# A change to a kernel

A Trainium2 kernel in Tile. Each change is traced through the code before it is run; then its result is given, and at the end why.

## The inputs

From the reference program:

~~~python
D_MODEL = 1024
BATCH = 1
SEQ = 512
DEPTH = 1
GRID_W = 64
CTX_LEN = 256
ATT_HEADS = 8
ATT_KV_HEADS = 2
ATT_GROUP = ATT_HEADS // ATT_KV_HEADS
ATT_HEAD_DIM = 64
ATT_WIDTH = ATT_HEADS * ATT_HEAD_DIM
ATT_KV_WIDTH = ATT_KV_HEADS * ATT_HEAD_DIM
WINDOW = 128
BLOCK = 128
ROPE_BASE = 10000.0
HG_WIDTH = D_MODEL // 2
HG_EXPAND = 128
HG_HEADS = HG_WIDTH // HG_EXPAND
CHUNK = 64
D_FF = 2816
N_MOD = 9
IN_WIDTH = ATT_WIDTH + 2 * ATT_KV_WIDTH + 5 * HG_WIDTH + 2 * D_MODEL
EPS = 1e-6
NEG_INF = -1e30
kernel_name = 'hybrid_dit_gqa_hgrn2_macaron'
_drawn_inputs = setup_inputs
def setup_inputs(seed: int = 0) -> dict:
    key = jax.random.key(seed)
    ks = jax.random.split(key, 20)
    f32 = jnp.float32
    def nrm(k, shape, scale):
        return jax.random.normal(k, shape, f32) * scale
    D = D_MODEL
    return {
        'x': nrm(ks[0], (BATCH, SEQ, D), 1.0),
        'c': nrm(ks[1], (BATCH, D), 1.0),
        'ctx': nrm(ks[2], (BATCH, CTX_LEN, D), 1.0),
        'c_ctx': nrm(ks[3], (D,), 1.0),
        'w_ada': nrm(ks[4], (DEPTH, D, N_MOD * D), 0.5 * D ** -0.5),
        'b_ada': nrm(ks[5], (DEPTH, N_MOD * D), 0.02),
        'norm_pre': 1.0 + nrm(ks[6], (DEPTH, 3, D), 0.02),
        'norm_post': 1.0 + nrm(ks[7], (DEPTH, 3, D), 0.02),
        'ffn1_w_in': nrm(ks[8], (DEPTH, D, 2 * D_FF), D ** -0.5),
        'ffn1_w_out': nrm(ks[9], (DEPTH, D_FF, D), D_FF ** -0.5),
        'ffn2_w_in': nrm(ks[10], (DEPTH, D, 2 * D_FF), D ** -0.5),
        'ffn2_w_out': nrm(ks[11], (DEPTH, D_FF, D), D_FF ** -0.5),
        'mix_w_in': nrm(ks[12], (DEPTH, D, IN_WIDTH), D ** -0.5),
        'attn_sink': nrm(ks[13], (DEPTH, ATT_HEADS), 0.5),
        'hgrn_lb_fwd': nrm(ks[14], (DEPTH + 1, HG_WIDTH), 0.5),
        'hgrn_lb_bwd': nrm(ks[15], (DEPTH + 1, HG_WIDTH), 0.5),
        'hgrn_norm': 1.0 + nrm(ks[16], (DEPTH, HG_WIDTH), 0.02),
        'w_o_attn': nrm(ks[17], (DEPTH, ATT_WIDTH, D), ATT_WIDTH ** -0.5),
        'w_o_hgrn': nrm(ks[18], (DEPTH, HG_WIDTH, D), HG_WIDTH ** -0.5),
        'w_out': nrm(ks[19], (DEPTH, D, D), D ** -0.5),
    }
def setup_inputs(seed=0):
    import zlib
    import numpy as np
    out = dict(_drawn_inputs(seed))
    spreads = {}
    factors = {'norm_pre': 5.931,
     'norm_post': 7.179,
     'attn_sink': 8.0,
     'hgrn_lb_fwd': 7.203,
     'hgrn_lb_bwd': 7.337,
     'hgrn_norm': 8.0}
    for name, (base, spread) in spreads.items():
        noise = np.random.default_rng([zlib.crc32(name.encode()), seed]).standard_normal(out[name].shape)
        drawn = base * np.exp(spread * noise) if base else spread * noise
        out[name] = __import__('jax').numpy.asarray(drawn.astype(out[name].dtype))
    for name, factor in factors.items():
        out[name] = (out[name] * factor).astype(out[name].dtype)
    return out
~~~

## The kernel

This version passes the check below. Parts that the changes do not touch are left out, as marked.

~~~python
from contextlib import ExitStack
import numpy as np
import concourse.bass as bass
import concourse.tile as tile
from concourse import mybir
from concourse.ap import AP
from concourse._compat import with_exitstack
F32 = mybir.dt.float32
F32R = mybir.dt.float32r
AF = mybir.ActivationFunctionType
ALU = mybir.AluOpType
AX = mybir.AxisListType
P = 128
D = 1024
KD = D // P
T = 512
L = 256
TA = T + L
NX = T // P
NT = TA // P
FF = 2816
NF = FF // P
EPS = 1e-6
HG = 512
NH = 4
HW_LEVELS = (1, 2, 4, 8, 16)
C_AQ, C_AK, C_AV, C_HQ, C_HF, C_HB, C_HI, C_HG, C_GA, C_GH = (
    0, 512, 640, 768, 1280, 1792, 2304, 2816, 3328, 4352)
R_B, R_PRE, R_LBF, R_LBB, R_C, R_CC = 0, 72, 96, 104, 112, 120
def view(ap, off, dims):
    return AP(ap.tensor, ap.offset + off, [ap.ap[0]] + [list(d) for d in dims])
@with_exitstack
def kernel_body(ctx: ExitStack, tc: tile.TileContext, i, out, dbg=None, stage=9):
    nc = tc.nc
    dbg = dbg or {}
    core = ctx.enter_context(tc.tile_pool(name="core", bufs=1))
    psum = ctx.enter_context(tc.tile_pool(name="psum", bufs=1, space=bass.MemoryType.PSUM))
# ... lines 38 to 41 left out
    def ps(tag="mm", shape=(P, 512)):
        return psum.tile(list(shape), F32, tag=tag, name=nm(tag), bufs=4)
    def ct(shape, tag, dt=F32, bufs=1, pool=None):
        return (pool or core).tile(list(shape), dt, tag=tag, name=nm(tag), bufs=bufs)
    def f32(ap):
        return ap.bitcast(F32)
    def split(hi, lo, src):
        nc.scalar.copy(hi, src)
        nc.vector.tensor_tensor(out=lo, in0=src, in1=f32(hi), op=ALU.subtract)
    ident = ct([P, P], "ident")
    nc.sync.dma_start(ident, i["ident"])
    ones = ct([P, P], "ones")
    nc.vector.memset(ones, 1.0)
# ... lines 55 to 57 left out
    st = start.enter_context(tc.tile_pool(name="st", bufs=1, reuse_waits="tile"))
# ... lines 59 to 68 left out
    pv = ps("aux")
    nc.tensor.transpose(pv[:, :P], rows, ident)
    vec = ct([P, P], "vec")
    nc.vector.tensor_copy(vec, pv[:, :P])
    cs = ct([P, 2, KD], "cs")
    nc.scalar.activation(cs.rearrange("p a b -> p (a b)"), vec[:, R_C:R_C + 16], AF.Silu)
    tok = [None] * NT
    for t in range(NT):
        tok[t] = ct([P, D], "tok", bufs=6)
    def load_tok(t):
        src = i["x"][0, t * P:(t + 1) * P, :] if t < NX else i["ctx"][0, (t - NX) * P:(t - NX + 1) * P, :]
        nc.sync.dma_start(tok[t], src)
    mcol = {}
    def make_cols(n, v, shift, scale):
        a = ct([P, KD], f"colA{n}{v}")
        b = ct([P, KD], f"colB{n}{v}")
        jb, js = 3 * n, 3 * n + 1
        nc.vector.tensor_tensor(out=b, in0=shift, in1=vec[:, R_B + jb * KD:R_B + (jb + 1) * KD], op=ALU.add)
        nc.vector.tensor_tensor(out=a, in0=scale, in1=vec[:, R_B + js * KD:R_B + (js + 1) * KD], op=ALU.add)
        nc.vector.scalar_tensor_tensor(out=a, in0=a, scalar=1.0, in1=vec[:, R_PRE + n * KD:R_PRE + (n + 1) * KD],
                                       op0=ALU.add, op1=ALU.mult)
        mcol[(n, v)] = (a, b)
    def start_mods():
        acc = [ps() for _ in range(4)]
        for k in range(KD):
            w = ct([P, 2 * D], "wa0", bufs=5, pool=st)
            nc.sync.dma_start(w, i["w_ada"][0, k * P:(k + 1) * P, 0:2 * D])
            for q in range(4):
                nc.tensor.matmul(acc[q][:2, :], lhsT=cs[:, :, k], rhs=w[:, q * 512:(q + 1) * 512],
                                 start=k == 0, stop=k == KD - 1)
            if k < NT:
                load_tok(k)
        row = ct([2, 2 * D], "mrow", pool=st)
        for q in range(4):
            if q % 2:
                nc.vector.tensor_copy(row[:, q * 512:(q + 1) * 512], acc[q][:2, :])
            else:
                nc.scalar.copy(row[:, q * 512:(q + 1) * 512], acc[q][:2, :])
        pt = ps("aux")
        for q in range(16):
            nc.tensor.transpose(pt[:, 2 * q:2 * q + 2], row[:, q * P:(q + 1) * P], ident[:2, :2])
        mt = ct([P, 2, KD, 2], "mt", pool=st)
        nc.vector.tensor_copy(mt.rearrange("p a b c -> p (a b c)"), pt[:, :32])
        for v in range(2):
            make_cols(0, v, mt[:, 0, :, v], mt[:, 1, :, v])
    start_mods()
    def rstd(z, n, scratch):
        ss = ct([P, 1], "ss", bufs=8)
        if isinstance(z, (list, tuple)):
            s2 = ct([P, 2], "ss2", bufs=4)
            for q, zz in enumerate(z):
                nc.scalar.activation(scratch[:, q * 512:(q + 1) * 512], zz, AF.Square, accum_out=s2[:, q:q + 1])
            nc.vector.tensor_tensor(out=ss, in0=s2[:, 0:1], in1=s2[:, 1:2], op=ALU.add)
        else:
            nc.scalar.activation(scratch, z, AF.Square, accum_out=ss)
        r = ct([P, 1], "rs", bufs=8)
        nc.gpsimd.tensor_scalar(ss, ss, float(n * EPS), None, ALU.add)
        nc.gpsimd.tensor_tensor(out=r, in0=ss, in1=mhalf, op=ALU.pow)
        return r
    def pre_xn(t, pool, bufs):
        xn = ct([P, D], "w4", bufs=bufs, pool=pool)
        r = rstd(tok[t], D, xn)
        nc.vector.tensor_scalar(xn, tok[t], r, float(D ** 0.5), ALU.mult, ALU.mult)
        return xn
    def make_hT(n, hh, hl, toks, xns, pool, act_every=2, tag="h32"):
        w = len(toks) * P
        c0 = toks[0] * P
        segs = []
        nx = sum(t < NX for t in toks) * P
        if nx:
            segs.append((0, nx, 0))
        if nx < w:
            segs.append((nx, w, 1))
        for k in range(KD):
            pt = ps("aux")
            for q, xn in enumerate(xns):
                nc.tensor.transpose(pt[:, q * P:(q + 1) * P], xn[:, k * P:(k + 1) * P], ident)
            h32 = ct([P, w], tag, bufs=2, pool=pool)
            for a, b, v in segs:
                ca, cb = mcol[(n, v)]
                hi = hh[:, k, c0 + a:c0 + b]
                nc.scalar.activation(hi, pt[:, a:b], AF.Identity, bias=cb[:, k:k + 1], scale=ca[:, k:k + 1])
                if k % act_every == 1:
                    nc.scalar.activation(h32[:, a:b], pt[:, a:b], AF.Identity, bias=cb[:, k:k + 1], scale=ca[:, k:k + 1])
                else:
                    nc.vector.tensor_scalar(h32[:, a:b], pt[:, a:b], ca[:, k:k + 1], cb[:, k:k + 1], ALU.mult, ALU.add)
            nc.vector.tensor_tensor(out=hl[:, k, c0:c0 + w], in0=h32[:, :w], in1=f32(hh[:, k, c0:c0 + w]), op=ALU.subtract)
    def load_w(src):
        w = ct([P, KD, P], "wraw", bufs=3)
        nc.sync.dma_start(w, src.rearrange("(k p) f -> p k f", p=P))
        return w
    def split_w(raw):
        hi = ct([P, KD, P], "wh", F32R, bufs=3)
        lo = ct([P, KD, P], "wl", F32R, bufs=3)
        split(hi, lo, raw)
        return hi, lo
    def mm3(outs, sh, sl, start, stop):
        for o, mh, ml in outs:
            nc.tensor.matmul(o, lhsT=sh, rhs=mh, start=start, stop=False)
            nc.tensor.matmul(o, lhsT=sh, rhs=ml, start=False, stop=False)
        for o, mh, ml in outs:
            nc.tensor.matmul(o, lhsT=sl, rhs=mh, start=False, stop=stop)
    def proj(w, hT, groups):
        wh, wl = w
        hh, hl = hT
        outs = [ps() for _ in groups]
        for k in range(KD):
            mm3([(o[:, :b - a], hh[:, k, a:b], hl[:, k, a:b]) for o, (a, b) in zip(outs, groups)],
                wh[:, k, :], wl[:, k, :], k == 0, k == KD - 1)
        return [o[:, :b - a] for o, (a, b) in zip(outs, groups)]
    def ffn(w_in, w_out, hT, groups, ntok, pool, pieces, yacc, last):
        gmax = max(b - a for a, b in groups)
        def in_tile(j):
            g = proj(split_w(load_w(w_in[:, j * P:(j + 1) * P])), hT, groups)
            u = proj(split_w(load_w(w_in[:, FF + j * P:FF + (j + 1) * P])), hT, groups)
            ah = ct([P, ntok * P], "acth", F32R, bufs=4, pool=pool)
            al = ct([P, ntok * P], "actl", F32R, bufs=4, pool=pool)
            for gp, up, (a, b) in zip(g, u, groups):
                s = ct([P, gmax], "sg", bufs=2, pool=pool)
                nc.scalar.activation(s[:, :b - a], gp, AF.Silu)
                m = ct([P, gmax], "am", bufs=2, pool=pool)
                nc.vector.tensor_tensor(out=m[:, :b - a], in0=s[:, :b - a], in1=up, op=ALU.mult)
                split(ah[:, a:b], al[:, a:b], m[:, :b - a])
            return ah, al
        def out_w(j):
            raw = ct([P, D], "w4", bufs=3, pool=pool)
            nc.sync.dma_start(raw, w_out[j * P:(j + 1) * P, :])
            hi = ct([P, D], "woh", F32R, bufs=3, pool=pool)
            lo = ct([P, D], "wol", F32R, bufs=3, pool=pool)
            split(hi, lo, raw)
            return hi, lo
        def out_phase(acts, ws, first, final):
            for t in range(ntok):
                o = [ps() for _ in range(2)]
                for q, ((ah, al), (wh, wl)) in enumerate(zip(acts, ws)):
                    mm3([(o[h], wh[:, h * 512:(h + 1) * 512], wl[:, h * 512:(h + 1) * 512]) for h in range(2)],
                        ah[:, t * P:(t + 1) * P], al[:, t * P:(t + 1) * P], q == 0, q == len(ws) - 1)
                if final:
                    last(t, o)
                    continue
                for h in range(2):
                    y = yacc[t][:, h * 512:(h + 1) * 512]
                    if first:
                        nc.scalar.copy(y, o[h])
                    else:
                        nc.vector.tensor_tensor(out=y, in0=y, in1=o[h], op=ALU.add)
        prev = None
        j = 0
        for n, size in enumerate(pieces):
            acts = []
            for q in range(size):
                acts.append(in_tile(j + q))
                if q == 0 and prev:
                    out_phase(*prev)
            ws = [out_w(j + q) for q in range(size)]
            prev = (acts, ws, n == 0, n == len(pieces) - 1)
            j += size
        out_phase(*prev)
    hh = ct([P, KD, TA], "hh", F32R)
    hl = ct([P, KD, TA], "hl", F32R)
    sets = ((0, 1, 2), (3, 4, 5))
    for s in sets:
        make_hT(0, hh, hl, s, [pre_xn(t, st, 3) for t in s], st)
    start.close()
    GROUPS = ((0, 384), (384, 768))
    PIECES = (1, 3, 3, 3, 3, 3, 3, 3)
    gg = {}
    with tc.tile_pool(name="f1", bufs=1, reuse_waits="tile") as f1:
        def mod_half(j, h, vs, f1):
            accs = [ct([P, 512], "macc", bufs=2, pool=f1) for _ in vs]
            for k in range(KD):
                w = ct([P, 512], "wa", bufs=3, pool=f1)
                nc.scalar.dma_start(w, i["w_ada"][0, k * P:(k + 1) * P, j * D + h * 512:j * D + (h + 1) * 512])
                for v, a in zip(vs, accs):
                    if k == 0:
                        nc.vector.tensor_scalar(a, w, cs[:, v, k:k + 1], None, ALU.mult)
                    else:
                        nc.vector.scalar_tensor_tensor(out=a, in0=w, scalar=cs[:, v, k:k + 1], in1=a,
                                                       op0=ALU.mult, op1=ALU.add)
            outs = []
            for v, a in zip(vs, accs):
                o = ps("aux")
                nc.tensor.matmul(o, lhsT=ones, rhs=a, start=True, stop=True)
                outs.append(o)
            return outs
        def mod_cols(n, vs, f1):
            cols = {(j, v): ct([P, KD], "mc", bufs=4, pool=f1) for j in range(2) for v in vs}
            for j in range(2):
                for h in range(2):
                    for v, o in zip(vs, mod_half(3 * n + j, h, vs, f1)):
                        m = ct([P, 512], "mx", bufs=2, pool=f1)
                        nc.vector.tensor_tensor(out=m.rearrange("p (a b) -> p a b", b=P),
                                                in0=o.rearrange("p (a b) -> p a b", b=P),
                                                in1=view(ident, 0, [(0, 4), (1, P)]), op=ALU.mult)
                        nc.vector.tensor_reduce(out=cols[j, v][:, h * 4:(h + 1) * 4],
                                                in_=m.rearrange("p (a b) -> p a b", b=P), axis=AX.X, op=ALU.add)
            for v in vs:
                make_cols(n, v, cols[0, v], cols[1, v])
        def mod_gate(n, vs, w, f1):
            j = 3 * n + 2
            for v in vs:
                gg[n, v] = ct([P, D], "gg", bufs=3)
            for h in range(2):
                cols = slice(h * 512, (h + 1) * 512)
                bb = ct([P, 512], "mx", bufs=2, pool=f1)
                b_ = i["b_ada"]
                nc.scalar.dma_start(bb, AP(b_.tensor, b_.offset + j * D + h * 512, [[0, P], [1, 512]]))
                gb = ct([P, 512], "mx", bufs=2, pool=f1)
                np_ = i["norm_post"]
                nc.scalar.dma_start(gb, AP(np_.tensor, np_.offset + n * D + h * 512, [[0, P], [1, 512]]))
                for v, o in zip(vs, mod_half(j, h, vs, f1)):
                    g = gg[n, v][:, cols]
                    nc.vector.tensor_tensor(out=g, in0=o, in1=bb, op=ALU.add)
                    nc.vector.scalar_tensor_tensor(out=g, in0=g, scalar=float(w), in1=gb, op0=ALU.mult, op1=ALU.mult)
        hh2 = ct([P, KD, TA], "hh", F32R)
        hl2 = ct([P, KD, TA], "hl", F32R)
        waiting = {}
        def post(t, o, n, v, w4, res):
            y = tok[t]
            for h in range(2):
                nc.vector.tensor_tensor(out=y[:, h * 512:(h + 1) * 512], in0=y[:, h * 512:(h + 1) * 512], in1=o[h], op=ALU.add)
            scr = ct([P, D], "w4", bufs=3, pool=w4)
            r = rstd(y, D, scr)
            nc.vector.scalar_tensor_tensor(out=y, in0=y, scalar=r, in1=gg[n, v], op0=ALU.mult, op1=ALU.mult)
            nc.vector.tensor_tensor(out=y, in0=y, in1=res, op=ALU.add)
        def last1(t, o):
            res = ct([P, D], "wraw", bufs=3)
            src = i["x"][0, t * P:(t + 1) * P, :] if t < NX else i["ctx"][0, (t - NX) * P:(t - NX + 1) * P, :]
            nc.sync.dma_start(res, src)
            post(t, o, 0, 0 if t < NX else 1, f1, res)
            if "x1" in dbg:
                nc.scalar.dma_start(dbg["x1"][t * P:(t + 1) * P, :], tok[t])
            if stage < 2:
                return
            waiting[t] = pre_xn(t, f1, 3)
            for s in sets:
                if t == s[-1]:
                    make_hT(1, hh2, hl2, s, [waiting[q] for q in s], f1, tag="sg")
        for t in range(NT):
            tok[t] = ct([P, D], "tok", bufs=6)
        tc_mods = [lambda: mod_gate(0, (0, 1), 0.5 * D ** 0.5, f1), lambda: mod_cols(1, (0, 1), f1),
                   lambda: mod_gate(1, (0,), D ** 0.5, f1), lambda: mod_cols(2, (0,), f1)]
        for m in tc_mods:
            m()
        ffn(i["ffn1_w_in"][0], i["ffn1_w_out"][0], (hh, hl), GROUPS, NT, f1, PIECES, tok, last1)
    hT = (hh2, hl2)
    W = i["mix_w_in"][0]
    def dump(name, ap):
        if name in dbg:
            nc.sync.dma_start(dbg[name], ap)
    mixp = ctx.enter_context(ExitStack())
    mx = mixp.enter_context(tc.tile_pool(name="mx", bufs=1, reuse_waits="tile"))
    rTh = ct([P, NH, T], "rTh", F32R, pool=mx)
    rTl = ct([P, NH, T], "rTl", F32R, pool=mx)
    def wcols(c):
        return split_w(load_w(W[:, c:c + P]))
    def proj_tok(c0, nblk, toks, take):
        for blk in range(nblk):
            ws = []
            for q in range(2):
                raw = ct([P, 4, 256], "wraw", bufs=3)
                c = c0 + blk * 256
                nc.sync.dma_start(raw, W[q * 512:(q + 1) * 512, c:c + 256].rearrange("(k p) f -> p k f", p=P))
                hi = ct([P, 4, 256], "wh", F32R, bufs=3)
                lo = ct([P, 4, 256], "wl", F32R, bufs=3)
                split(hi, lo, raw)
                ws.append((hi, lo))
            for t in toks:
                o = ps()
                for k in range(KD):
                    hi, lo = ws[k // 4]
                    mm3([(o[:, :256], hi[:, k % 4, :], lo[:, k % 4, :])],
                        hT[0][:, k, t * P:(t + 1) * P], hT[1][:, k, t * P:(t + 1) * P], k == 0, k == KD - 1)
                take(t, blk, o[:, :256])
    with tc.tile_pool(name="mh", bufs=1, reuse_waits="tile") as mh:
        m6 = ct([P, 6, 32], "m6", pool=mh)
        nc.sync.dma_start(m6, i["m6"].rearrange("p (a b) -> p a b", b=32))
        hn = i["hgrn_norm"]
        gs = ct([P, NX, HG], "gs", pool=mh)
        vt = ct([P, NT, HG], "vt", pool=mh)
# ... lines 349 to 352 left out
        nc.scalar.activation(lb, lb, AF.Sigmoid)
        nc.vector.tensor_scalar(oml, lb, -1.0, 1.0, ALU.mult, ALU.add)
        o_tok = [ct([P, 2, HG], "tok", bufs=6) for _ in range(2)]
        def hgrn_in(n):
            F = ct([P, 2, TA], "F", pool=mh)
            for d, c0 in ((1, C_HF), (0, C_HB)):
                for o, (a, b) in zip(proj(wcols(c0 + n * P), hT, GROUPS), GROUPS):
                    nc.scalar.activation(F[:, d, a:b], o, AF.Sigmoid)
            oq, = proj(wcols(C_HQ + n * P), hT, ((0, T),))
            q = ct([P, T], "q", pool=mh)
            nc.scalar.activation(q, oq, AF.Sigmoid)
            nc.vector.tensor_tensor(out=q, in0=q, in1=oq, op=ALU.mult)
            return F, q
        def hgrn_head(n, F, q):
            K = ct([P, 2, TA], "K", pool=mh)
# ... lines 368 to 370 left out
            Q = ct([P, 2, T], "Q", bufs=2, pool=mh)
# ... lines 372 to 374 left out
            at = ps("aux")
            dg = [ps("aux") for _ in range(2)]
# ... lines 377 to 419 left out
            A = ct([P, NX, P], "A", pool=mh)
# ... lines 421 to 433 left out
            KT = ct([P, 10, P], "KT", pool=mh)
            for s0 in range(0, 10, 4):
                part = seq[s0:s0 + 4]
                pt = ps("aux")
# ... lines 438 to 440 left out
            U = {}
            for s0 in range(0, 10, 4):
                part = seq[s0:s0 + 4]
                pu = ps("aux")
# ... lines 445 to 448 left out
            S = ct([P, 2, NX, P], "S", pool=mh)
# ... lines 450 to 459 left out
            po = ps("aux")
# ... lines 461 to 466 left out
            for u in range(2):
                nc.scalar.copy(o_tok[u][:, :, n * P:(n + 1) * P],
                               po[:, 2 * u * P:(2 * u + 2) * P].rearrange("p (a b) -> p a b", b=P))
        def take_v(t, blk, o):
            nc.scalar.copy(vt[:, t, blk * 256:(blk + 1) * 256], o)
        gb = ct([P, HG], "hgb", pool=mh)
        nc.sync.dma_start(gb, AP(hn.tensor, hn.offset, [[0, P], [1, HG]]))
        def take_hg(t, blk, o):
            g = gs[:, t, blk * 256:(blk + 1) * 256]
            nc.scalar.activation(g, o, AF.Sigmoid)
            nc.vector.tensor_tensor(out=g, in0=g, in1=o, op=ALU.mult)
            nc.vector.scalar_tensor_tensor(out=g, in0=g, scalar=float(HG ** 0.5), in1=gb[:, blk * 256:(blk + 1) * 256],
                                           op0=ALU.mult, op1=ALU.mult)
        ins = hgrn_in(0)
        proj_tok(C_HI, 2, range(NT), take_v)
        for n in range(NH):
            now = ins
            if n + 1 < NH:
                ins = hgrn_in(n + 1)
            else:
                proj_tok(C_HG, 2, range(NX), take_hg)
            hgrn_head(n, *now)
        for t in range(NX):
            o = o_tok[t // 2][:, t % 2, :]
# ... lines 491 to 496 left out
            pt = ps("aux")
            for t in range(NX):
                nc.tensor.transpose(pt[:, t * P:(t + 1) * P], gs[:, t, k * P:(k + 1) * P], ident)
            split(rTh[:, k, :], rTl[:, k, :], pt)
    if stage < 4:
        return
    oap = mixp.enter_context(tc.tile_pool(name="oa", bufs=1, reuse_waits="tile", side="right"))
    oah = ct([P, 4, T], "oah", F32R, pool=oap)
    oal = ct([P, 4, T], "oal", F32R, pool=oap)
    with tc.tile_pool(name="ma", bufs=1, reuse_waits="tile") as ma:
# ... lines 507 to 517 left out
        swap = [(u + 16) % 32 for u in range(32)]
        def rope(hi, lo, o):
            z = ct([P, T], "s", bufs=5, pool=ma)
            nc.scalar.copy(z, o)
# ... lines 522 to 529 left out
        KG = ((0, T), (T, TA))
# ... lines 531 to 539 left out
            pt = ps("aux")
# ... lines 541 to 586 left out
            oo = ps("aux")
# ... lines 588 to 590 left out
                pt = ps("aux")
# ... lines 592 to 620 left out
    with tc.tile_pool(name="mg", bufs=1, reuse_waits="tile") as mg:
        merged = {}
        def gate_sig(n):
# ... lines 624 to 627 left out
            return s[:, :T], s[:, T:]
        def merge(n, sa, sh):
            raw = ct([P, KD, P], "wraw", bufs=3)
            cc = slice(n * P, (n + 1) * P)
            for u in range(2):
                nc.sync.dma_start(raw[64 * u:64 * u + 64, 0:4, :],
                                  i["w_o_attn"][0, 256 * u:256 * u + 256, cc].rearrange("(g p) f -> p g f", p=64))
            nc.sync.dma_start(raw[:, 4:8, :], i["w_o_hgrn"][0, :, cc].rearrange("(k p) f -> p k f", p=P))
            wh, wl = split_w(raw)
            oa_, oh_ = ps(), ps()
            for k in range(4):
                mm3([(oa_, oah[:, k, :], oal[:, k, :])], wh[:, k, :], wl[:, k, :], k == 0, k == 3)
            for k in range(4):
                mm3([(oh_, rTh[:, k, :], rTl[:, k, :])], wh[:, 4 + k, :], wl[:, 4 + k, :], k == 0, k == 3)
            nc.vector.tensor_tensor(out=sa, in0=sa, in1=oa_, op=ALU.mult)
            nc.vector.tensor_tensor(out=sh, in0=sh, in1=oh_, op=ALU.mult)
            nc.vector.tensor_tensor(out=sa, in0=sa, in1=sh, op=ALU.add)
            hi = ct([P, T], "mgh", F32R, bufs=8, pool=mg)
            lo = ct([P, T], "mgl", F32R, bufs=8, pool=mg)
            split(hi, lo, sa)
            merged[n] = (hi, lo)
# ... lines 649 to 651 left out
            if n:
                merge(n - 1, *sigs[n - 1])
        merge(KD - 1, *sigs[KD - 1])
        wo_h = ct([P, 6, D], "hh", F32R)
        wo_l = ct([P, 6, D], "hl", F32R)
        wout = []
        for k in range(KD):
            raw = ct([P, D], "wraw", bufs=3)
            nc.sync.dma_start(raw, i["w_out"][0, k * P:(k + 1) * P, :])
            if k < 6:
                hi, lo = wo_h[:, k, :], wo_l[:, k, :]
            else:
                hi, lo = ct([P, D], "wh", F32R, bufs=3), ct([P, D], "wl", F32R, bufs=3)
            split(hi, lo, raw)
            wout.append((hi, lo))
        hh3 = ct([P, KD, TA], "hh", F32R)
        hl3 = ct([P, KD, TA], "hl", F32R)
        xns = []
        for t in range(NX):
            o = [ps("aux") for _ in range(2)]
            for k in range(KD):
                wh, wl = wout[k]
                mh_, ml_ = merged[k]
                mm3([(o[h], wh[:, h * 512:(h + 1) * 512], wl[:, h * 512:(h + 1) * 512]) for h in range(2)],
                    mh_[:, t * P:(t + 1) * P], ml_[:, t * P:(t + 1) * P], k == 0, k == KD - 1)
            z = ct([P, D], "tok", bufs=6)
            r = rstd(o, D, z)
            for h in range(2):
                hc = slice(h * 512, (h + 1) * 512)
                nc.vector.scalar_tensor_tensor(out=z[:, hc], in0=o[h], scalar=r, in1=gg[1, 0][:, hc], op0=ALU.mult, op1=ALU.mult)
            nc.vector.tensor_tensor(out=tok[t], in0=tok[t], in1=z, op=ALU.add)
            if "x2" in dbg:
                nc.sync.dma_start(dbg["x2"][t * P:(t + 1) * P, :], tok[t])
            xns.append(pre_xn(t, mg, 4))
        make_hT(2, hh3, hl3, range(NX), xns, mg)
    mixp.close()
    if stage < 6:
        return
    with tc.tile_pool(name="f2", bufs=1, reuse_waits="tile") as f2:
        mod_gate(2, (0,), 0.5 * D ** 0.5, f2)
        yacc = [ct([P, D], "tok", bufs=6) for _ in range(2)] + [ct([P, D], "yacc", bufs=2, pool=f2) for _ in range(2)]
        def last2(t, o):
            y = yacc[t]
            for h in range(2):
                nc.vector.tensor_tensor(out=y[:, h * 512:(h + 1) * 512], in0=y[:, h * 512:(h + 1) * 512], in1=o[h], op=ALU.add)
            scr = ct([P, D], "w4", bufs=3, pool=f2)
            r = rstd(y, D, scr)
            nc.vector.scalar_tensor_tensor(out=y, in0=y, scalar=r, in1=gg[2, 0], op0=ALU.mult, op1=ALU.mult)
            nc.vector.tensor_tensor(out=y, in0=y, in1=tok[t], op=ALU.add)
            nc.sync.dma_start(out[0, t * P:(t + 1) * P, :], y)
        ffn(i["ffn2_w_in"][0], i["ffn2_w_out"][0], (hh3, hl3), ((0, T),), NX, f2, PIECES, yacc, last2)
_INS = ["x", "c", "ctx", "c_ctx", "w_ada", "b_ada", "norm_pre", "norm_post", "ffn1_w_in", "ffn1_w_out",
        "ffn2_w_in", "ffn2_w_out", "mix_w_in", "attn_sink", "hgrn_lb_fwd", "hgrn_lb_bwd", "hgrn_norm",
        "w_o_attn", "w_o_hgrn", "w_out"]
def shape_constants():
# ... lines 707 to 719 left out
    return {"ident": np.eye(P, dtype=f), "cos": np.tile(cos, (2, 1)).astype(f), "sin": np.tile(sin, (2, 1)).astype(f),
            "m6": np.tile(m6, (4, 1)), "lr": np.where(lr, f(0), f(-8e30)).astype(f)}
def kernel(**inputs):
# ... lines 723 to 727 left out
    args = {n: nc.dram_tensor(n, a.shape, mybir.dt.from_np(a.dtype), kind="ExternalInput").ap()
            for n, a in arrays.items()}
    out = nc.dram_tensor("y", (1, T, D), F32, kind="ExternalOutput").ap()
# ... lines 731 to 735 left out
~~~

## The check

Each version is built for the chip and then run in the instruction-level simulator with its race detector on. The run must end, and the outputs must be finite and agree with the reference within bounds. A version can fail by a data race, a semaphore race, a deadlock, NaN or inf, wrong values, a read of memory that it has not written, or a refusal by the build. The simulator fills memory that was never written with NaN and refuses most reads of bytes that still belong to an earlier tile. Tile gives a tile its slot at its first write; tiles of one tag take their slots in the order in which the code first writes them, while other ready work may be reordered; a deadlock over slots is found when the kernel is built. The race detector takes semaphore waits and drains, with what follows from them, as order. Queue order serves between TensorE's matmuls and transposes, except in the row-tile case below; on another engine it does not order a compute instruction's write after an earlier compute instruction's read, whatever the distance. It also counts as data races, when nothing orders them, two engines on one PSUM bank and 32-partition quadrant, reads included; two matmuls from different row tiles of one tiling mode into one bank and quadrant; and two Pool instructions in which different Q7 cores both read or both write the same 16 partitions, the cores being counted from each operand's start partition. A wait on an engine's compute instruction covers its earlier compute instructions. Most reads of SBUF or PSUM bytes last written under another tensor's name are refused, padding included.

## Change 1, to the kernel above

~~~diff
--- before.py
+++ after.py
@@ -48,6 +48,12 @@
     def split(hi, lo, src):
         nc.scalar.copy(hi, src)
         nc.vector.tensor_tensor(out=lo, in0=src, in1=f32(hi), op=ALU.subtract)
+    def mm3(outs, sh, sl, start, stop):
+        for o, mh, ml in outs:
+            nc.tensor.matmul(o, lhsT=sh, rhs=mh, start=start, stop=False)
+            nc.tensor.matmul(o, lhsT=sh, rhs=ml, start=False, stop=False)
+        for o, mh, ml in outs:
+            nc.tensor.matmul(o, lhsT=sl, rhs=mh, start=False, stop=stop)
     ident = ct([P, P], "ident")
     nc.sync.dma_start(ident, i["ident"])
     ones = ct([P, P], "ones")
@@ -89,15 +95,22 @@
                                        op0=ALU.add, op1=ALU.mult)
         mcol[(n, v)] = (a, b)
     def start_mods():
+        csh = ct([P, 2, KD], "csh", F32R, pool=st)
+        csl = ct([P, 2, KD], "csl", F32R, pool=st)
+        split(csh, csl, cs)
         acc = [ps() for _ in range(4)]
         for k in range(KD):
-            w = ct([P, 2 * D], "wa0", bufs=5, pool=st)
+            w = ct([P, 2 * D], "wa0", bufs=3, pool=st)
             nc.sync.dma_start(w, i["w_ada"][0, k * P:(k + 1) * P, 0:2 * D])
-            for q in range(4):
-                nc.tensor.matmul(acc[q][:2, :], lhsT=cs[:, :, k], rhs=w[:, q * 512:(q + 1) * 512],
-                                 start=k == 0, stop=k == KD - 1)
-            if k < NT:
-                load_tok(k)
+            wh = ct([P, 2 * D], "wa0h", F32R, bufs=2, pool=st)
+            wl = ct([P, 2 * D], "wa0l", F32R, bufs=2, pool=st)
+            split(wh, wl, w)
+            mm3([(acc[q][:2, :], wh[:, q * 512:(q + 1) * 512], wl[:, q * 512:(q + 1) * 512]) for q in range(4)],
+                csh[:, :, k], csl[:, :, k], k == 0, k == KD - 1)
+            if 2 <= k < 5:
+                load_tok(k - 2)
+        for t in range(3, NT):
+            load_tok(t)
         row = ct([2, 2 * D], "mrow", pool=st)
         for q in range(4):
             if q % 2:
@@ -125,8 +138,7 @@
         nc.gpsimd.tensor_scalar(ss, ss, float(n * EPS), None, ALU.add)
         nc.gpsimd.tensor_tensor(out=r, in0=ss, in1=mhalf, op=ALU.pow)
         return r
-    def pre_xn(t, pool, bufs):
-        xn = ct([P, D], "w4", bufs=bufs, pool=pool)
+    def pre_xn(t, xn):
         r = rstd(tok[t], D, xn)
         nc.vector.tensor_scalar(xn, tok[t], r, float(D ** 0.5), ALU.mult, ALU.mult)
         return xn
@@ -162,12 +174,15 @@
         lo = ct([P, KD, P], "wl", F32R, bufs=3)
         split(hi, lo, raw)
         return hi, lo
-    def mm3(outs, sh, sl, start, stop):
-        for o, mh, ml in outs:
-            nc.tensor.matmul(o, lhsT=sh, rhs=mh, start=start, stop=False)
-            nc.tensor.matmul(o, lhsT=sh, rhs=ml, start=False, stop=False)
-        for o, mh, ml in outs:
-            nc.tensor.matmul(o, lhsT=sl, rhs=mh, start=False, stop=stop)
+    def proj_all(ws, hT, groups):
+        hh, hl = hT
+        outs = [[ps() for _ in groups] for _ in ws]
+        for g, (a, b) in enumerate(groups):
+            for n, (wh, wl) in enumerate(ws):
+                for k in range(KD):
+                    mm3([(outs[n][g][:, :b - a], hh[:, k, a:b], hl[:, k, a:b])],
+                        wh[:, k, :], wl[:, k, :], k == 0, k == KD - 1)
+        return [[o[:, :b - a] for o, (a, b) in zip(out, groups)] for out in outs]
     def proj(w, hT, groups):
         wh, wl = w
         hh, hl = hT
@@ -176,14 +191,34 @@
             mm3([(o[:, :b - a], hh[:, k, a:b], hl[:, k, a:b]) for o, (a, b) in zip(outs, groups)],
                 wh[:, k, :], wl[:, k, :], k == 0, k == KD - 1)
         return [o[:, :b - a] for o, (a, b) in zip(outs, groups)]
-    def ffn(w_in, w_out, hT, groups, ntok, pool, pieces, yacc, last):
+    background = []
+    def tick(n):
+        while n and background:
+            try:
+                next(background[0])
+                n -= 1
+            except StopIteration:
+                background.pop(0)
+    def ffn(w_in, w_out, hT, groups, ntok, pool, pieces, yacc, last, groups0=None, pre=None, ticks=0, final_pre=None):
         gmax = max(b - a for a, b in groups)
+        def in_w(j, u):
+            return split_w(load_w(w_in[:, u * FF + j * P:u * FF + (j + 1) * P]))
         def in_tile(j):
-            g = proj(split_w(load_w(w_in[:, j * P:(j + 1) * P])), hT, groups)
-            u = proj(split_w(load_w(w_in[:, FF + j * P:FF + (j + 1) * P])), hT, groups)
+            if j == 0 and groups0:
+                ws = pre or [in_w(0, 0), in_w(0, 1)]
+                gs_ = groups0
+                g, u = proj_all(ws, hT, gs_)
+            else:
+                gs_ = groups
+                w = in_w(j, 0)
+                tick(ticks)
+                g = proj(w, hT, groups)
+                w = in_w(j, 1)
+                tick(ticks)
+                u = proj(w, hT, groups)
             ah = ct([P, ntok * P], "acth", F32R, bufs=4, pool=pool)
             al = ct([P, ntok * P], "actl", F32R, bufs=4, pool=pool)
-            for gp, up, (a, b) in zip(g, u, groups):
+            for gp, up, (a, b) in zip(g, u, gs_):
                 s = ct([P, gmax], "sg", bufs=2, pool=pool)
                 nc.scalar.activation(s[:, :b - a], gp, AF.Silu)
                 m = ct([P, gmax], "am", bufs=2, pool=pool)
@@ -191,7 +226,7 @@
                 split(ah[:, a:b], al[:, a:b], m[:, :b - a])
             return ah, al
         def out_w(j):
-            raw = ct([P, D], "w4", bufs=3, pool=pool)
+            raw = ct([P, D], "w4", bufs=3 if ntok == NX else 4, pool=pool)
             nc.sync.dma_start(raw, w_out[j * P:(j + 1) * P, :])
             hi = ct([P, D], "woh", F32R, bufs=3, pool=pool)
             lo = ct([P, D], "wol", F32R, bufs=3, pool=pool)
@@ -223,40 +258,68 @@
             ws = [out_w(j + q) for q in range(size)]
             prev = (acts, ws, n == 0, n == len(pieces) - 1)
             j += size
+        tick(1000)
+        if final_pre:
+            final_pre()
         out_phase(*prev)
+    W = i["mix_w_in"][0]
+    def wcols(c):
+        return split_w(load_w(W[:, c:c + P]))
+    def tok_w(c):
+        ws = []
+        for q in range(2):
+            raw = ct([P, 4, 256], "wraw", bufs=3)
+            nc.sync.dma_start(raw, W[q * 512:(q + 1) * 512, c:c + 256].rearrange("(k p) f -> p k f", p=P))
+            hi = ct([P, 4, 256], "wh", F32R, bufs=3)
+            lo = ct([P, 4, 256], "wl", F32R, bufs=3)
+            split(hi, lo, raw)
+            ws.append((hi, lo))
+        return ws
+    def v_w(blk):
+        return tok_w(C_HI + blk * 256)
+    def proj_tok(ws, hT, toks, take):
+        for t in toks:
+            o = ps()
+            for k in range(KD):
+                hi, lo = ws[k // 4]
+                mm3([(o[:, :256], hi[:, k % 4, :], lo[:, k % 4, :])],
+                    hT[0][:, k, t * P:(t + 1) * P], hT[1][:, k, t * P:(t + 1) * P], k == 0, k == KD - 1)
+            take(t, o[:, :256])
     hh = ct([P, KD, TA], "hh", F32R)
     hl = ct([P, KD, TA], "hl", F32R)
     sets = ((0, 1, 2), (3, 4, 5))
     for s in sets:
-        make_hT(0, hh, hl, s, [pre_xn(t, st, 3) for t in s], st)
+        make_hT(0, hh, hl, s, [pre_xn(t, ct([P, D], "w4", bufs=3, pool=st)) for t in s], st)
     start.close()
     GROUPS = ((0, 384), (384, 768))
     PIECES = (1, 3, 3, 3, 3, 3, 3, 3)
     gg = {}
     with tc.tile_pool(name="f1", bufs=1, reuse_waits="tile") as f1:
-        def mod_half(j, h, vs, f1):
-            accs = [ct([P, 512], "macc", bufs=2, pool=f1) for _ in vs]
+        def mod_half(j, h, vs, pool):
+            accs = [ct([P, 512], "macc", bufs=2, pool=pool) for _ in vs]
             for k in range(KD):
-                w = ct([P, 512], "wa", bufs=3, pool=f1)
-                nc.scalar.dma_start(w, i["w_ada"][0, k * P:(k + 1) * P, j * D + h * 512:j * D + (h + 1) * 512])
+                w = ct([P, 512], "wa", bufs=3, pool=pool)
+                nc.sync.dma_start(w, i["w_ada"][0, k * P:(k + 1) * P, j * D + h * 512:j * D + (h + 1) * 512])
                 for v, a in zip(vs, accs):
                     if k == 0:
                         nc.vector.tensor_scalar(a, w, cs[:, v, k:k + 1], None, ALU.mult)
                     else:
                         nc.vector.scalar_tensor_tensor(out=a, in0=w, scalar=cs[:, v, k:k + 1], in1=a,
                                                        op0=ALU.mult, op1=ALU.add)
+                yield
             outs = []
             for v, a in zip(vs, accs):
                 o = ps("aux")
                 nc.tensor.matmul(o, lhsT=ones, rhs=a, start=True, stop=True)
                 outs.append(o)
             return outs
-        def mod_cols(n, vs, f1):
-            cols = {(j, v): ct([P, KD], "mc", bufs=4, pool=f1) for j in range(2) for v in vs}
+        def mod_cols(n, vs, pool):
+            cols = {(j, v): ct([P, KD], "mc", bufs=4, pool=pool) for j in range(2) for v in vs}
             for j in range(2):
                 for h in range(2):
-                    for v, o in zip(vs, mod_half(3 * n + j, h, vs, f1)):
-                        m = ct([P, 512], "mx", bufs=2, pool=f1)
+                    outs = yield from mod_half(3 * n + j, h, vs, pool)
+                    for v, o in zip(vs, outs):
+                        m = ct([P, 512], "mx", bufs=2, pool=pool)
                         nc.vector.tensor_tensor(out=m.rearrange("p (a b) -> p a b", b=P),
                                                 in0=o.rearrange("p (a b) -> p a b", b=P),
                                                 in1=view(ident, 0, [(0, 4), (1, P)]), op=ALU.mult)
@@ -264,19 +327,19 @@
                                                 in_=m.rearrange("p (a b) -> p a b", b=P), axis=AX.X, op=ALU.add)
             for v in vs:
                 make_cols(n, v, cols[0, v], cols[1, v])
-        def mod_gate(n, vs, w, f1):
+        def mod_gate(n, vs, w, pool):
             j = 3 * n + 2
             for v in vs:
                 gg[n, v] = ct([P, D], "gg", bufs=3)
             for h in range(2):
                 cols = slice(h * 512, (h + 1) * 512)
-                bb = ct([P, 512], "mx", bufs=2, pool=f1)
-                b_ = i["b_ada"]
-                nc.scalar.dma_start(bb, AP(b_.tensor, b_.offset + j * D + h * 512, [[0, P], [1, 512]]))
-                gb = ct([P, 512], "mx", bufs=2, pool=f1)
-                np_ = i["norm_post"]
-                nc.scalar.dma_start(gb, AP(np_.tensor, np_.offset + n * D + h * 512, [[0, P], [1, 512]]))
-                for v, o in zip(vs, mod_half(j, h, vs, f1)):
+                outs = yield from mod_half(j, h, vs, pool)
+                bb = ct([P, 512], "mx", bufs=2, pool=pool)
+                b_, np_ = i["b_ada"], i["norm_post"]
+                nc.sync.dma_start(bb, AP(b_.tensor, b_.offset + j * D + h * 512, [[0, P], [1, 512]]))
+                gb = ct([P, 512], "mx", bufs=2, pool=pool)
+                nc.sync.dma_start(gb, AP(np_.tensor, np_.offset + n * D + h * 512, [[0, P], [1, 512]]))
+                for v, o in zip(vs, outs):
                     g = gg[n, v][:, cols]
                     nc.vector.tensor_tensor(out=g, in0=o, in1=bb, op=ALU.add)
                     nc.vector.scalar_tensor_tensor(out=g, in0=g, scalar=float(w), in1=gb, op0=ALU.mult, op1=ALU.mult)
@@ -287,32 +350,35 @@
             y = tok[t]
             for h in range(2):
                 nc.vector.tensor_tensor(out=y[:, h * 512:(h + 1) * 512], in0=y[:, h * 512:(h + 1) * 512], in1=o[h], op=ALU.add)
-            scr = ct([P, D], "w4", bufs=3, pool=w4)
+            scr = ct([P, D], "w4", bufs=4, pool=w4)
             r = rstd(y, D, scr)
             nc.vector.scalar_tensor_tensor(out=y, in0=y, scalar=r, in1=gg[n, v], op0=ALU.mult, op1=ALU.mult)
             nc.vector.tensor_tensor(out=y, in0=y, in1=res, op=ALU.add)
+            return scr
         def last1(t, o):
             res = ct([P, D], "wraw", bufs=3)
             src = i["x"][0, t * P:(t + 1) * P, :] if t < NX else i["ctx"][0, (t - NX) * P:(t - NX + 1) * P, :]
             nc.sync.dma_start(res, src)
-            post(t, o, 0, 0 if t < NX else 1, f1, res)
+            scr = post(t, o, 0, 0 if t < NX else 1, f1, res)
             if "x1" in dbg:
                 nc.scalar.dma_start(dbg["x1"][t * P:(t + 1) * P, :], tok[t])
             if stage < 2:
                 return
-            waiting[t] = pre_xn(t, f1, 3)
+            waiting[t] = pre_xn(t, scr)
             for s in sets:
                 if t == s[-1]:
                     make_hT(1, hh2, hl2, s, [waiting[q] for q in s], f1, tag="sg")
         for t in range(NT):
             tok[t] = ct([P, D], "tok", bufs=6)
-        tc_mods = [lambda: mod_gate(0, (0, 1), 0.5 * D ** 0.5, f1), lambda: mod_cols(1, (0, 1), f1),
-                   lambda: mod_gate(1, (0,), D ** 0.5, f1), lambda: mod_cols(2, (0,), f1)]
-        for m in tc_mods:
-            m()
-        ffn(i["ffn1_w_in"][0], i["ffn1_w_out"][0], (hh, hl), GROUPS, NT, f1, PIECES, tok, last1)
+        background += [mod_gate(0, (0, 1), 0.5 * D ** 0.5, f1), mod_cols(1, (0, 1), f1),
+                       mod_gate(1, (0,), D ** 0.5, f1), mod_cols(2, (0,), f1)]
+        first_w = []
+        def final_pre():
+            first_w.append(v_w(0))
+            first_w.append(wcols(C_HF))
+        ffn(i["ffn1_w_in"][0], i["ffn1_w_out"][0], (hh, hl), GROUPS, NT, f1, PIECES, tok, last1,
+            groups0=GROUPS, ticks=3, final_pre=final_pre)
     hT = (hh2, hl2)
-    W = i["mix_w_in"][0]
     def dump(name, ap):
         if name in dbg:
             nc.sync.dma_start(dbg[name], ap)
@@ -320,26 +386,6 @@
     mx = mixp.enter_context(tc.tile_pool(name="mx", bufs=1, reuse_waits="tile"))
     rTh = ct([P, NH, T], "rTh", F32R, pool=mx)
     rTl = ct([P, NH, T], "rTl", F32R, pool=mx)
-    def wcols(c):
-        return split_w(load_w(W[:, c:c + P]))
-    def proj_tok(c0, nblk, toks, take):
-        for blk in range(nblk):
-            ws = []
-            for q in range(2):
-                raw = ct([P, 4, 256], "wraw", bufs=3)
-                c = c0 + blk * 256
-                nc.sync.dma_start(raw, W[q * 512:(q + 1) * 512, c:c + 256].rearrange("(k p) f -> p k f", p=P))
-                hi = ct([P, 4, 256], "wh", F32R, bufs=3)
-                lo = ct([P, 4, 256], "wl", F32R, bufs=3)
-                split(hi, lo, raw)
-                ws.append((hi, lo))
-            for t in toks:
-                o = ps()
-                for k in range(KD):
-                    hi, lo = ws[k // 4]
-                    mm3([(o[:, :256], hi[:, k % 4, :], lo[:, k % 4, :])],
-                        hT[0][:, k, t * P:(t + 1) * P], hT[1][:, k, t * P:(t + 1) * P], k == 0, k == KD - 1)
-                take(t, blk, o[:, :256])
     with tc.tile_pool(name="mh", bufs=1, reuse_waits="tile") as mh:
         m6 = ct([P, 6, 32], "m6", pool=mh)
         nc.sync.dma_start(m6, i["m6"].rearrange("p (a b) -> p a b", b=32))
@@ -353,10 +399,11 @@
         nc.scalar.activation(lb, lb, AF.Sigmoid)
         nc.vector.tensor_scalar(oml, lb, -1.0, 1.0, ALU.mult, ALU.add)
         o_tok = [ct([P, 2, HG], "tok", bufs=6) for _ in range(2)]
-        def hgrn_in(n):
+        def hgrn_in(n, pf=None):
             F = ct([P, 2, TA], "F", pool=mh)
             for d, c0 in ((1, C_HF), (0, C_HB)):
-                for o, (a, b) in zip(proj(wcols(c0 + n * P), hT, GROUPS), GROUPS):
+                outs = pf if pf and d else proj(wcols(c0 + n * P), hT, GROUPS)
+                for o, (a, b) in zip(outs, GROUPS):
                     nc.scalar.activation(F[:, d, a:b], o, AF.Sigmoid)
             oq, = proj(wcols(C_HQ + n * P), hT, ((0, T),))
             q = ct([P, T], "q", pool=mh)
@@ -467,24 +514,38 @@
             for u in range(2):
                 nc.scalar.copy(o_tok[u][:, :, n * P:(n + 1) * P],
                                po[:, 2 * u * P:(2 * u + 2) * P].rearrange("p (a b) -> p a b", b=P))
-        def take_v(t, blk, o):
-            nc.scalar.copy(vt[:, t, blk * 256:(blk + 1) * 256], o)
+        def take_v(blk):
+            return lambda t, o: nc.scalar.copy(vt[:, t, blk * 256:(blk + 1) * 256], o)
         gb = ct([P, HG], "hgb", pool=mh)
         nc.sync.dma_start(gb, AP(hn.tensor, hn.offset, [[0, P], [1, HG]]))
-        def take_hg(t, blk, o):
-            g = gs[:, t, blk * 256:(blk + 1) * 256]
-            nc.scalar.activation(g, o, AF.Sigmoid)
-            nc.vector.tensor_tensor(out=g, in0=g, in1=o, op=ALU.mult)
-            nc.vector.scalar_tensor_tensor(out=g, in0=g, scalar=float(HG ** 0.5), in1=gb[:, blk * 256:(blk + 1) * 256],
-                                           op0=ALU.mult, op1=ALU.mult)
-        ins = hgrn_in(0)
-        proj_tok(C_HI, 2, range(NT), take_v)
+        def take_hg(blk):
+            def take(t, o):
+                g = gs[:, t, blk * 256:(blk + 1) * 256]
+                nc.scalar.activation(g, o, AF.Sigmoid)
+                nc.vector.tensor_tensor(out=g, in0=g, in1=o, op=ALU.mult)
+                nc.vector.scalar_tensor_tensor(out=g, in0=g, scalar=float(HG ** 0.5), in1=gb[:, blk * 256:(blk + 1) * 256],
+                                               op0=ALU.mult, op1=ALU.mult)
+            return take
+        v0, hf0 = first_w
+        pf = [ps(), ps()]
+        def part(g):
+            a, b = GROUPS[g]
+            for k in range(KD):
+                mm3([(pf[g][:, :b - a], hT[0][:, k, a:b], hT[1][:, k, a:b])],
+                    hf0[0][:, k, :], hf0[1][:, k, :], k == 0, k == KD - 1)
+        proj_tok(v0, hT, range(3), take_v(0))
+        part(0)
+        proj_tok(v0, hT, range(3, NT), take_v(0))
+        part(1)
+        ins = hgrn_in(0, [pf[g][:, :b - a] for g, (a, b) in enumerate(GROUPS)])
+        proj_tok(v_w(1), hT, range(NT), take_v(1))
         for n in range(NH):
             now = ins
             if n + 1 < NH:
                 ins = hgrn_in(n + 1)
             else:
-                proj_tok(C_HG, 2, range(NX), take_hg)
+                for blk in range(2):
+                    proj_tok(tok_w(C_HG + blk * 256), hT, range(NX), take_hg(blk))
             hgrn_head(n, *now)
         for t in range(NX):
             o = o_tok[t // 2][:, t % 2, :]
@@ -500,7 +561,8 @@
             split(rTh[:, k, :], rTl[:, k, :], pt)
     if stage < 4:
         return
-    oap = mixp.enter_context(tc.tile_pool(name="oa", bufs=1, reuse_waits="tile", side="right"))
+    oactx = ExitStack()
+    oap = oactx.enter_context(tc.tile_pool(name="oa", bufs=1, reuse_waits="tile", side="right"))
     oah = ct([P, 4, T], "oah", F32R, pool=oap)
     oal = ct([P, 4, T], "oal", F32R, pool=oap)
     with tc.tile_pool(name="ma", bufs=1, reuse_waits="tile") as ma:
@@ -652,6 +714,8 @@
             if n:
                 merge(n - 1, *sigs[n - 1])
         merge(KD - 1, *sigs[KD - 1])
+        oactx.close()
+        yw = mixp.enter_context(tc.tile_pool(name="yw", bufs=1, reuse_waits="tile", side="right"))
         wo_h = ct([P, 6, D], "hh", F32R)
         wo_l = ct([P, 6, D], "hl", F32R)
         wout = []
@@ -661,9 +725,11 @@
             if k < 6:
                 hi, lo = wo_h[:, k, :], wo_l[:, k, :]
             else:
-                hi, lo = ct([P, D], "wh", F32R, bufs=3), ct([P, D], "wl", F32R, bufs=3)
+                hi, lo = ct([P, D], "yh", F32R, bufs=2, pool=yw), ct([P, D], "yl", F32R, bufs=2, pool=yw)
             split(hi, lo, raw)
             wout.append((hi, lo))
+        w2 = i["ffn2_w_in"][0]
+        pre2 = [split_w(load_w(w2[:, 0:P])), split_w(load_w(w2[:, FF:FF + P]))]
         hh3 = ct([P, KD, TA], "hh", F32R)
         hl3 = ct([P, KD, TA], "hl", F32R)
         xns = []
@@ -682,13 +748,14 @@
             nc.vector.tensor_tensor(out=tok[t], in0=tok[t], in1=z, op=ALU.add)
             if "x2" in dbg:
                 nc.sync.dma_start(dbg["x2"][t * P:(t + 1) * P, :], tok[t])
-            xns.append(pre_xn(t, mg, 4))
-        make_hT(2, hh3, hl3, range(NX), xns, mg)
+            xns.append(pre_xn(t, ct([P, D], "w4", bufs=4, pool=mg)))
+            if t % 2:
+                make_hT(2, hh3, hl3, (t - 1, t), xns[-2:], mg)
     mixp.close()
     if stage < 6:
         return
     with tc.tile_pool(name="f2", bufs=1, reuse_waits="tile") as f2:
-        mod_gate(2, (0,), 0.5 * D ** 0.5, f2)
+        background.append(mod_gate(2, (0,), 0.5 * D ** 0.5, f2))
         yacc = [ct([P, D], "tok", bufs=6) for _ in range(2)] + [ct([P, D], "yacc", bufs=2, pool=f2) for _ in range(2)]
         def last2(t, o):
             y = yacc[t]
@@ -699,7 +766,8 @@
             nc.vector.scalar_tensor_tensor(out=y, in0=y, scalar=r, in1=gg[2, 0], op0=ALU.mult, op1=ALU.mult)
             nc.vector.tensor_tensor(out=y, in0=y, in1=tok[t], op=ALU.add)
             nc.sync.dma_start(out[0, t * P:(t + 1) * P, :], y)
-        ffn(i["ffn2_w_in"][0], i["ffn2_w_out"][0], (hh3, hl3), ((0, T),), NX, f2, PIECES, yacc, last2)
+        ffn(i["ffn2_w_in"][0], i["ffn2_w_out"][0], (hh3, hl3), ((0, T),), NX, f2, PIECES, yacc, last2,
+            groups0=((0, 256), (256, T)), pre=pre2, ticks=1)
 _INS = ["x", "c", "ctx", "c_ctx", "w_ada", "b_ada", "norm_pre", "norm_post", "ffn1_w_in", "ffn1_w_out",
         "ffn2_w_in", "ffn2_w_out", "mix_w_in", "attn_sink", "hgrn_lb_fwd", "hgrn_lb_bwd", "hgrn_norm",
         "w_o_attn", "w_o_hgrn", "w_out"]
~~~

### Trace

1. Hunks in order.
 - `mm3` moves up, body unchanged.
 - `start_mods`: new `csh`/`csl` (64 B each), `wa0` 5 to 3 buffers, new `wa0h`/`wa0l` with 2 each; three-term matmuls into four "mm" banks; `load_tok` calls shifted.
 - `pre_xn` takes its tile from the caller.
 - `proj_all` is new: four "mm" tiles.
 - `background`/`tick`; `ffn` gains `groups0`, `pre`, `ticks`, `final_pre`; "w4" is 4 in f1.
 - `W`, `wcols`, `tok_w`, `proj_tok` move or change.
 - `mod_half`, `mod_cols`, `mod_gate` become generators; their DMAs go to the sync queue.
 - `post` returns `scr`, reused as xn.
 - `first_w` holds three "wh"/"wl" tiles across the pool change; `pf` and `part`.
 - `oactx` closes early; pool `yw` holds "yh"/"yl".
 - `pre2`; `make_hT(2, ...)` moves inside the token loop.
 - f2: background gate, split `groups0`.

2. `start_mods`. `split(csh, csl, cs)` writes all 16 columns before the first `mm3`. k=0: start on each of four banks by the first matmul; k=7: stop on the last. Each bank has one accumulation group, so no zero region is shared. `load_tok`: k=2,3,4 load tokens 0,1,2, then the loop loads 3,4,5, so all six are written.

3. Space while st is open. "wa0" falls from 40 to 24 KiB and the halves add 32, so st grows 16 KiB. Core about 122.5 KiB (gg counted), st visible about 56 + 8 + 12 + 3 + 0.6, about 202 KiB. That stays under the roughly 208 KiB usable, with a few small tiles in lines left out.

4. Space while f1 is open, in bytes. Core: ident, ones, vec 1536; tok 24576; hh and hl 49152; wraw, wh, wl 36864; gg 12288; small tiles about 1056: 125472. f1: acth, actl, woh, wol 49152; sg, am 6144; w4 16384; macc 4096; wa 6144; mx 4096; mc 128: 86144. Total 211616 against about 212,800. It fits by about 1,200 bytes on the printed tiles.

5. Do the background generators finish before their results are read? Yields: 16 + 32 + 16 + 32 = 96. Ticks: 21 tiles with two calls of 3 give 126. `tick(1000)` also drains before the last `out_phase`, so `gg[0, v]` exists at `last1`. f2 has 16 yields against 42. Generators run one at a time, so "macc" and "mx" never interleave.

6. `proj_all` writes outs[0][0], outs[1][0], outs[0][1], outs[1][1], four banks for four buffers, and the consumer reads g then u per group. With ffn2, groups 0..256 and 256..512 fit `s` of 512 columns. Closed by `zip(g, u, gs_)`.

7. `scr` in `last1`: Square writes it, then `pre_xn` writes Square and then xn over it; Tile orders these by tile dependencies. Three waiting tiles plus one spare in "w4" of 4, and `make_hT` reads them at t=2 and t=5. No slot is short.

8. `first_w`: v_w(0) takes two "wh" slots and `wcols(C_HF)` the third. Nothing in the last `out_phase` asks for "wh"; `res` uses "wraw", freed by the splits. The next "wh" writer is the `C_HB` weight in `hgrn_in(0)`, after both `proj_tok(v0, ...)` calls. `pf[0]` stays in one "mm" slot while o3..o5 use the others; `pf[1]` can take one freed by `take_v`. `pf if pf and d` uses it for d=1, which is C_HF. Consistent.

9. `oactx.close()` follows `merge(KD - 1, ...)`, the last reader of `oah`/`oal`; `yw` needs 16 KiB on the same side, as oa had. `pre2` takes two of three "wh" slots, and only ffn2 asks for more.

10. The token loop of the output projection. `wo_h = ct([P, 6, D], "hh", F32R)` and `hh3 = ct([P, KD, TA], "hh", F32R)` use one tag, and `ct` defaults to `bufs=1`. Is the slot free when hh3 is first written? `wo_h[:, k, :]` for k=0..5 is read by `mm3` in every trip, t=0,1,2,3. hh3's first write is `nc.scalar.activation(hi, pt[:, a:b], ...)` in `make_hT`.
 Formerly that call followed the loop. Now `if t % 2:` issues it at t=1, with trips 2 and 3 still to read `wo_h`.

11. Can the scheduler run trips 2 and 3 first, while the activation waits for the slot? The banks decide. Trip 2 needs `o = [ps("aux") for _ in range(2)]`, tag "aux", four buffers. `make_hT` at t=1 creates eight `pt = ps("aux")`, one per k, written by transposes earlier in the code than trip 2's `o`. Tiles of one tag are first written in code order.
 So pt0..pt3 fill the four banks once trip 1's `o` is released. pt4 needs one of them released. Each is released only after the activation to hh3 at its k has read it. Each of those activations needs the "hh" slot, held by `wo_h` until the matmuls of t=3. Those matmuls need `o` of trips 2 and 3, behind pt4..pt7 in the "aux" order. The cycle is closed: hh3 waits on wo_h, wo_h on trips 2 and 3, those on aux, aux on hh3.
 "hl" has the same conflict between `wo_l` and `hl3`.

12. Might some edge of the cycle be missing? Sizes are 6*1024*4 = 24576 and 8*768*4 = 24576, one slot exactly, with no second buffer in the tag. xns of trip 1 are ready, so nothing delays pt0. The DVE copy to `h32` also reads pt, but it cannot release the bank alone. No reordering permitted by the tag order breaks it.

13. f2: `background.append(mod_gate(2, ...))` takes the slot of `gg[0, 0]`, last read in ffn1; `pre2` weights are used at j=0. Nothing further there.

14. Weighing. The space sums in steps 3 and 4 are tight but fit; data dependencies are Tile's. The slot cycle of steps 10 and 11 holds on every schedule and would be found while the kernel is built. The forecast is a deadlock over the "hh"/"hl" and "aux" slots.

Verdict before the run: it deadlocks (chance of passing: 3 in 100).

### Result

The version deadlocked.

~~~text
DeadlockException: Deadlock detected!
Tile wh_1692_10156 (needed by I-10158, InstTensorCopy from kernel.py::49) is waiting for a slot of tag 'wh' of pool 'core' (bufs=3); all of that tag's slots are held by wh_1592_9588, wh_1595_9594, wh_1685_10120.
Tile wraw_1722_10312 (needed by I-10313, InstDMACopy from kernel.py::170) is waiting for a slot of tag 'wraw' of pool 'core' (bufs=3); all of that tag's slots are held by wraw_1691_10154, wraw_1708_10236, wraw_1713_10270.
Tile aux_1625_9766 (needed by I-9767, InstMatmult from kernel.py::157) is waiting for a slot of tag 'aux' of pool 'psum' (bufs=4); all of that tag's slots are held by aux_1617_9738, aux_1619_9745, aux_1621_9752, aux_1623_9759.
Tile hh_1597_9598 (needed by I-9742, InstActivation from kernel.py::162) is waiting for a slot of tag 'hh' of pool 'core' (bufs=1); all of that tag's slots are held by hh_1577_9548.
If the tiles on a line above must be live at the same time, raise bufs= for their tag or give some of them another tag.
  line 799, in kernel: with tile.TileContext(nc) as tc:
~~~

## Trying a fix

Steps 10 and 11 found it: hh_1597 is `hh3`, hh_1577 `wo_h`; aux_1617 to aux_1623 are the first four `pt`, aux_1625 the fifth. The wh and wraw lines follow, since ffn2 needs `hh3` before `pre2` frees wh_1592 and wh_1595. A repair must issue `make_hT` after trip 3.

~~~diff
--- before.py
+++ after.py
@@ -750,6 +750,6 @@
                 nc.sync.dma_start(dbg["x2"][t * P:(t + 1) * P, :], tok[t])
             xns.append(pre_xn(t, ct([P, D], "w4", bufs=4, pool=mg)))
-            if t % 2:
-                make_hT(2, hh3, hl3, (t - 1, t), xns[-2:], mg)
+        for t in range(1, NX, 2):
+            make_hT(2, hh3, hl3, (t - 1, t), xns[t - 1:t + 1], mg)
     mixp.close()
     if stage < 6:
~~~

All eight `o` tiles now precede every `pt` in the "aux" order, so the matmuls of trips 2 and 3 finish reading `wo_h` and `wo_l` before `hh3` and `hl3` need the slots. The four xns fit the four "w4" buffers of mg, and no tile grows. The pairs and `pre2` stay. What remains is a fault hidden behind the deadlock: a later slot order in ffn2, a race, or a value outside its bounds from the split `w_ada` product. Chance of passing: 85 in 100.

The patched version passed the check.

The patched version passed the check and was not run on a chip, so the patch cures the slot cycle, with no fault hidden behind it for the check. It gives up an overlap the change sought: the first pair's transposes before trips 2 and 3. "A repair must issue `make_hT` after trip 3" is too strong: keeping the output weights out of "hh" and "hl", where space allows, would also break the cycle.

## Why change 1 failed

The deciding rule is Tile's: first writes within one tag keep the order of the code, and a slot passes on only after the last use of the tile that holds it. Other ready work may be reordered, but not across that order.

Before the change, `make_hT` followed the whole token loop. Every `o` under "aux" and every read of `wo_h` and `wo_l` then came ahead of the first `pt` and the first write of `hh3`, so sharing a single-buffer tag was harmless.

On a chip. The build stops while the instructions are being ordered, so no program exists and nothing reaches a chip.

The trace in hindsight. The forecast before the first run was right, and steps 10 and 11 decided it. The message confirms the "hh" and "aux" cycle. It does not list the "hl" twin that step 11 names. The code shows that conflict: the first write of `hl3` reads `hh3`, so it stands behind the blocked activation, and its slot is held by `wo_l`, which trips 2 and 3 still read.

The sums recount: 96 background yields against 126 ticks, and 125472 + 86144 = 211616 bytes, about 1,200 under the usable space of about 212,800. Steps 3 and 4 rest partly on small tiles in left-out lines. The patched version passes with both pool layouts unchanged, so the space fits.

To carry over. When a consumer call is moved into a loop, check whether it needs a slot of a tag whose slots are all held by tiles that later trips still read. Also check whether those trips need a slot of another tag that the moved call's tiles take first in code order and cannot release until the call goes on.
